# A change to a kernel

A Trainium2 kernel in Tile. Each change is traced through the code before it is run; then its result is given, and at the end why.

## The inputs

From the reference program:

~~~python
D_MODEL = 1024
BATCH = 1
SEQ = 1024
DEPTH = 1
HEAD_DIM = 64
NA_HEADS = 8
NA_WIDTH = NA_HEADS * HEAD_DIM
NA_KH = 8
NA_KW = 16
GRID_W = 64
SWA_Q_HEADS = 8
SWA_KV_HEADS = 2
SWA_WIDTH = SWA_Q_HEADS * HEAD_DIM
SWA_KV_WIDTH = SWA_KV_HEADS * HEAD_DIM
SWA_WINDOW = 128
SWA_BLOCK = 128
ROPE_THETA = 10000.0
MIX_WIDTH = NA_WIDTH + SWA_WIDTH
LN_EPS = 1e-5
MASK_VALUE = -1e30
SECTION_WIDTHS = (NA_WIDTH, NA_WIDTH, NA_WIDTH, NA_WIDTH, SWA_WIDTH, SWA_KV_WIDTH, SWA_KV_WIDTH, SWA_WIDTH)
IN_WIDTH = sum(SECTION_WIDTHS)
SPLIT_POINTS = tuple(sum(SECTION_WIDTHS[:i + 1]) for i in range(len(SECTION_WIDTHS) - 1))
DEEPNORM_ALPHA = (2.0 * DEPTH) ** 0.25
DEEPNORM_BETA = (8.0 * DEPTH) ** -0.25
kernel_name = "hymba_natten_swa_deepnorm_encoder"
_drawn_inputs = setup_inputs
def setup_inputs(seed: int = 0) -> dict:
    key = jax.random.key(seed)
    k_x, k_in, k_rpb, k_sink, k_out, k_g, k_b = jax.random.split(key, 7)
    x = jax.random.normal(k_x, (BATCH, SEQ, D_MODEL), jnp.float32)
    col_scale = jnp.concatenate([
        jnp.ones((2 * NA_WIDTH,), jnp.float32),
        jnp.full((NA_WIDTH,), DEEPNORM_BETA, jnp.float32),
        jnp.ones((NA_WIDTH + SWA_WIDTH + SWA_KV_WIDTH,), jnp.float32),
        jnp.full((SWA_KV_WIDTH,), DEEPNORM_BETA, jnp.float32),
        jnp.ones((SWA_WIDTH,), jnp.float32),
    ])
    w_in = jax.random.normal(k_in, (DEPTH, D_MODEL, IN_WIDTH), jnp.float32) * (D_MODEL ** -0.5) * col_scale
    rel_pos_bias = 0.02 * jax.random.normal(k_rpb, (DEPTH, NA_HEADS, 2 * NA_KH - 1, 2 * NA_KW - 1), jnp.float32)
    sink_logits = 0.5 * jax.random.normal(k_sink, (DEPTH, SWA_Q_HEADS), jnp.float32)
    w_out = jax.random.normal(k_out, (DEPTH, MIX_WIDTH, D_MODEL), jnp.float32) * (MIX_WIDTH ** -0.5) * DEEPNORM_BETA
    ln_gain = 1.0 + 0.02 * jax.random.normal(k_g, (DEPTH, D_MODEL), jnp.float32)
    ln_bias = 0.02 * jax.random.normal(k_b, (DEPTH, D_MODEL), jnp.float32)
    return {"x": x, "w_in": w_in, "rel_pos_bias": rel_pos_bias, "sink_logits": sink_logits,
            "w_out": w_out, "ln_gain": ln_gain, "ln_bias": ln_bias}
def setup_inputs(seed=0):
    import zlib
    import numpy as np
    out = dict(_drawn_inputs(seed))
    spreads = {}
    factors = {'rel_pos_bias': 64.0, 'sink_logits': 64.0, 'ln_gain': 7.316, 'ln_bias': 7.415}
    for name, (base, spread) in spreads.items():
        noise = np.random.default_rng([zlib.crc32(name.encode()), seed]).standard_normal(out[name].shape)
        drawn = base * np.exp(spread * noise) if base else spread * noise
        out[name] = __import__('jax').numpy.asarray(drawn.astype(out[name].dtype))
    for name, factor in factors.items():
        out[name] = (out[name] * factor).astype(out[name].dtype)
    return out
~~~

## The kernel

This version passes the check below. Parts that the changes do not touch are left out, as marked.

~~~python
from contextlib import ExitStack
import concourse.bass as bass
import concourse.tile as tile
from concourse import mybir
from concourse.masks import make_identity
F32 = mybir.dt.float32
F32R = mybir.dt.float32r
F16 = mybir.dt.float16
I32 = mybir.dt.int32
BF16 = mybir.dt.bfloat16
AF = mybir.ActivationFunctionType
ALU = mybir.AluOpType
S = 1024
# ... lines 14 to 23 left out
QSCALE = 2.0 ** -15
LTT, LPP, BH, ND, NA, NX, F1 = 1, 6, 9, 1, 1, 8, 0.2
NSPLIT, NP = 6, 2
# ... lines 27 to 30 left out
NR = 8
FILL = ORDER[NPRO:]
FILL_AT = [0, 8, 17, 25, 33, 41, 49, 57, 66, 74, 82, 90, 98, 106, 113, 121, 123.5, 126, 128, 131, 136]
ZTAG = {"z3": "zv", "zb3": "zc", "z2": "zs", "zb1": "zd", "zb2": "ze"}
KO = (2, 3, 4, 5, 6, 7, 0, 1)
X1_AT = ((0,), (1,), (2,), (3, 4), (5,), (6, 7), (), ())
# ... lines 37 to 49 stand in the diff
ROPE_PERM = list(range(0, 16)) + list(range(32, 48)) + list(range(16, 32)) + list(range(48, 64))
SWAP = list(range(16, 32)) + list(range(0, 16))
def hybrid_block(ctx, tc, xT, x, wt, wv, wo, bias, sink, gain, lbias, cos, sin, bmask, out):
    nc = tc.nc
    PS = bass.MemoryType.PSUM
    const = ctx.enter_context(tc.tile_pool(name="const", bufs=1))
    big = ctx.enter_context(tc.tile_pool(name="big", bufs=8))
    wp = ctx.enter_context(tc.tile_pool(name="wp", bufs=3))
    zp = ctx.enter_context(tc.tile_pool(name="zp", bufs=1))
    dram = ctx.enter_context(tc.tile_pool(name="dram", bufs=1, space=bass.MemoryType.DRAM))
    ps2 = ctx.enter_context(tc.tile_pool(name="ps2", bufs=2, space=PS))
    ps1 = ctx.enter_context(tc.tile_pool(name="ps1", bufs=1, space=PS))
    def bank(tag):
        bufs = {"pj": 2, "s": 4, "t": 2}[tag]
        return (ps1 if bufs == 1 else ps2).tile([128, 512], F32, tag=tag, name=f"ps_{tag}", bufs=bufs)
    vd = dram.tile([4, GW, ROWS, 4 * VE], F16, name="vd")
    td = dram.tile([4, 128, 4, 1024], F16, name="td")
    taken = [0]
    def big_tile(name, shape=(128, 2, 512), dt=F32R):
        n = taken[0]
        taken[0] += 1
        tag = "big" if n < 8 or 16 <= n < 24 or n >= 32 + NS else "big2"
        return big.tile(list(shape), dt, tag=tag, name=name)
    xh, xl, x16h, x16l = {}, {}, {}, {}
    for half in range(2):
        for k in range(KT):
            t = big_tile(f"x{half}{k}", dt=F32 if half else F32R)
# ... lines 77 to 80 left out
    identf = const.tile([128, 128], F32, name="identf")
    make_identity(nc, identf)
    vb = zp.tile([128, 8, 2, 2, HD], F16, tag="zv", name="vb", bufs=1)
    vsc = const.tile([128, 1], F32, name="vsc")
    vrs = const.tile([128, 1], F32, name="vrs")
    zc = const.tile([128, 3], F32, name="zc")
    zi = const.tile([128, 2], F32, name="zi")
    mc = const.tile([128, 1], F32, name="mc")
# ... lines 89 to 94 stand in the diff
    unit = const.tile([128, 2], F32, name="unit")
    runit = const.tile([128, 2], F32, name="runit")
    xrs, xsc, wvs = unit[:, 0:1], runit[:, 0:1], runit[:, 1:2]
    vdq = const.tile([128, 1], F32, name="vdq")
    NW = NPRO + 1
    wm = const.tile([128, 2 * NPRO + NS], F32, name="wm")
    wg = const.tile([128, NW], F32, name="wg")
    wsc = const.tile([128, NW], F32, name="wsc")
    inv = const.tile([128, NW], F32, name="inv")
    sg = const.tile([128, 3], F32, name="sg")
    rsg = const.tile([128, 1], F32, name="rsg")
    junk = zp.tile([128, 2048], BF16, tag="ze", name="junk", bufs=1)
    warm = const.tile([128, 128], F16, name="warm")
    nc.vector.memset(warm, 0.0)
    ones = const.tile([128, 128], BF16, name="ones")
    nc.vector.memset(ones, 2.0 ** -13)
    bm = const.tile([128, 384], F32, name="bm")
    sk = const.tile([128, 8], F32, name="sk")
    nsk = const.tile([128, 8], F32, name="nsk")
    raws, parts, tiles = {}, {}, {}
    def stk(kind):
        if kind == "q":
            return tiles["kq"].tile([128, S], F16, tag="qs", name="qs", bufs=4)
        return tiles["kq"].tile([128, S], F16, tag="ks", name="ks", bufs=8)
    ENG = ("act", "dve", "pool", "sp")
# ... lines 120 to 133 stand in the diff
            events.setdefault(ran[0] + after, []).append(op.emit)
# ... lines 135 to 141 stand in the diff
            d.step is not None and d.step + d.lag < clock["step"] + (same and op.prio == 0 and d.eng == "act") for d in op.deps)]
# ... lines 143 to 148 stand in the diff
                need(*op.deps)
                queues[op.eng].remove(op)
                op.emit()
    NH = 2 * len(ORDER)
    NL = NH - 2 * NR
    def w_load(m):
        if m < NL:
            raw = wp.tile([128, 4, 128], F32, tag="wr", name=f"wr{m}", bufs=5)
            nc.sync.dma_start(raw, wt[m // 2, m % 2])
            raws[m] = raw
    def w_split(m):
        if m >= NH:
            return
        def hi():
            h = wp.tile([128, 4, 128], F16, tag="wh", name=f"wh{m}", bufs=4)
            l = wp.tile([128, 4, 128], F16, tag="wl", name=f"wl{m}", bufs=4)
            parts[m] = (h, l)
            nc.scalar.activation(h, raws[m], AF.Copy, scale=scale)
        def lo():
            h, l = parts[m]
            raw = raws.pop(m)
            nc.gpsimd.tensor_scalar(raw, raw, scale, 1.0, op0=ALU.mult, op1=ALU.mult)
            nc.gpsimd.tensor_sub(l, raw, h)
# ... lines 172 to 178 stand in the diff
    w_ops, stk_ops, load_ops = {}, {}, {}
    def w_scan(m):
        nc.scalar.activation(junk[:, :512], raws[m].rearrange("p k c -> p (k c)"), AF.Abs, accum_out=wm[:, m:m + 1])
    def w_scale(n):
        g, v = wg[:, n:n + 1], inv[:, n:n + 1]
# ... lines 184 to 186 left out
        nc.vector.tensor_reduce(g, ps[:, :m], axis=mybir.AxisListType.X, op=ALU.add if n < NPRO else ALU.max)
        nc.vector.tensor_scalar_max(g, g, 2.0 ** -30)
        nc.vector.tensor_scalar(g.bitcast(I32), g.bitcast(I32), 0x7F800000, None, op0=ALU.bitwise_and)
        nc.vector.tensor_scalar(wsc[:, n:n + 1].bitcast(I32), g.bitcast(I32), 0x7F800000, None, op0=ALU.bitwise_xor)
        nc.vector.tensor_scalar(v, g, xrs, 0.5, op0=ALU.mult, op1=ALU.mult)
        nk, nq = ORDER.index("kb"), ORDER.index("qb0")
# ... lines 193 to 195 left out
        if n == NPRO:
            for i, (a, b) in enumerate(((nk, nq), (nk, NPRO), (NPRO, NPRO))):
                nc.vector.tensor_scalar(sg[:, i:i + 1], inv[:, a:a + 1], inv[:, b:b + 1], -0.125 / QSCALE ** 2,
                                        op0=ALU.mult, op1=ALU.mult)
            nc.vector.reciprocal(rsg, sg[:, 2:3])
            nc.vector.tensor_reduce(zi[:, 0:1], inv, axis=mybir.AxisListType.X, op=ALU.max)
            nc.vector.reciprocal(zi[:, 1:2], zi[:, 0:1])
            nc.vector.tensor_scalar_mul(zc[:, 0:1], zi[:, 1:2], MSCALE)
            for i, a in ((1, NPRO - 1), (2, NPRO)):
                nc.vector.tensor_scalar(zc[:, i:i + 1], inv[:, a:a + 1], zi[:, 1:2], 0.5 * MSCALE, op0=ALU.mult, op1=ALU.mult)
            nc.vector.tensor_scalar(mc, zi[:, 0:1], vsc, 0.5 / MSCALE, op0=ALU.mult, op1=ALU.mult)
# ... lines 207 to 211 left out
    def split_hl(h, l, src, scaled, eng):
        def hi():
            if scaled:
                nc.scalar.activation(h(), src, AF.Copy, scale=QSCALE)
            else:
                nc.scalar.copy(h(), src)
        def lo():
            if scaled:
                nc.vector.scalar_tensor_tensor(l(), src, QSCALE, h(), op0=ALU.mult, op1=ALU.subtract)
            else:
                (nc.gpsimd if eng == "pool" else nc.vector).tensor_sub(l(), src, h())
        return hi, lo
# ... lines 224 to 227 left out
    def taken_from(src, a, by_col):
        return src[a].rearrange("p (r c) -> p c r", c=GW) if by_col else src[a]
    def split_q(p, half, src, dep=None):
        col = dep is None
        ops = []
        prio = 0 if dep is None else 1
        eng = "pool" if dep and clock["step"] is not None else "dve"
        for j in range(2):
            a, o = slice(64 * j, 64 * j + 64), slice(64 - 64 * j, 128 - 64 * j)
            hi, lo = split_hl(lambda j=j, a=a: place(own("q", p, j), a, half, col),
                              lambda j=j, o=o: place(own("q", p, j), o, half, col),
                              taken_from(src, a, col), dep is None, eng)
            o1 = enq("act", hi, dep, prio=prio, after=28 if dep else 0)
            ops.append(enq(eng, lo, o1, prio=prio, after=32 if dep else 0))
            stk_ops.setdefault((p, j, half), []).append(ops[-1])
        return ops
    def split_k(p, half, src, dep=None):
        col = dep is None
        ops = []
        prio = 0 if dep is None else 1
        eng = "pool" if dep and clock["step"] is not None else "dve"
        for j in range(2):
            a, o = slice(64 * j, 64 * j + 64), slice(64 - 64 * j, 128 - 64 * j)
            hi, lo = split_hl(lambda j=j, a=a: place(own("kh", p, j), a, half, col),
                              lambda j=j, a=a: place(own("kl", p, j), a, half, col),
                              taken_from(src, a, col), dep is None, eng)
            def dup_(w, j=j, a=a, o=o):
                t = own(w, p, j)
                nc.gpsimd.tensor_copy(place(t, o, half, col), place(t, a, half, col))
# ... lines 257 to 264 stand in the diff
        live = clock["step"] is not None
        sl = slice(512 * half, 512 * half + 512)
        eng, mul = ("pool", nc.gpsimd) if live else ("dve", nc.vector)
        raw = tiles["ap"].tile([128, 1024], F32, tag="va", name="rp_raw", bufs=6)[:, :512]
        sw = tiles["ap"].tile([128, 1024], F32, tag="va", name="rp_sw", bufs=6)[:, :512]
        o1 = enq("act", lambda: nc.scalar.activation(raw, ps, AF.Copy, scale=QSCALE), prio=0)
        o2 = enq("dve", lambda: nc.vector.stream_shuffle(sw, raw, SWAP), o1, after=2)
        o3 = enq(eng, lambda: mul.tensor_mul(raw, raw, tiles["cos"][:, sl]), o2, after=3)
        o4 = enq(eng, lambda: mul.tensor_mul(sw, sw, tiles["sin"][:, sl]), o2, after=3)
        o5 = enq(eng, lambda: mul.tensor_add(raw, raw, sw), o3, o4, after=4)
        return raw, o1, o5
    def evac(name, half, ps):
# ... lines 277 to 279 left out
        n = ORDER.index(name)
        if kind in ("kb", "qb"):
            raw, o1, o5 = rope(ps, half)
            if kind == "kb":
                split_k("b", half, raw, o5)
            else:
                split_q(f"b{p}", half, raw, o5)
            return [o1]
# ... lines 288 to 291 left out
        e = 4 + p if kind == "zb" else p
        if half == 0:
            zt[e] = zslot(f"z{e}", ZTAG.get(name, "z"))
        if name in ORDER[:3]:
            nc.scalar.activation(zt[e][:, sl], ps, AF.Silu, scale=inv[:, n:n + 1])
            return []
        half_inv = invt[:, 0:1] if n < NPRO else invt[:, 1:2]
        o = enq("act", lambda: nc.scalar.activation(zt[e][:, sl], ps, AF.Tanh, scale=half_inv), prio=0)
        o2 = enq("dve", lambda: nc.vector.scalar_tensor_tensor(
            zt[e][:, sl], zt[e][:, sl], 1.0, ps, op0=ALU.add, op1=ALU.mult), o, prio=0)
        stk_ops.setdefault(name, []).append(o2)
        return [o2]
# ... lines 304 to 307 left out
    def new_group():
        if len(groups) >= 2:
            need(*groups[-2])
        return bank("pj")
    def project(name):
        n = ORDER.index(name)
        w_split(2 * n + 2)
        for half in range(2):
            ps = new_group()
            for k in range(KT):
# ... lines 318 to 328 left out
                for i, (a, b) in enumerate(((h, x16h), (h, x16l), (l, x16h))):
                    mv = b[half, k]
# ... lines 331 to 351 left out
    with ExitStack() as vctx:
        vp = vctx.enter_context(tc.tile_pool(name="vp", bufs=2))
# ... lines 354 to 357 left out
        for _ in range(26):
# ... lines 359 to 363 left out
        def load_x(half, k, cuts=(0, 512)):
            raw = xraw[k] = vp.tile([128, 512], F32, tag="xr", name="xraw", bufs=4)
# ... lines 366 to 374 left out
        def load_wv(k, cuts=(0, 640)):
            raw = wraw[k] = wv_stage(k)
# ... lines 377 to 426 left out
        AXX = mybir.AxisListType.X
        xm = const.tile([128, 16], F32, name="xm")
        def x_max(half, k):
            i = 8 * half + k
            nc.vector.tensor_reduce(xm[:, i:i + 1], xh[half, k] if half else xh[half, k].bitcast(F32), axis=AXX, op=ALU.max,
                                    apply_absolute_value=True)
# ... lines 433 to 437 left out
        def scales():
# ... lines 439 to 449 left out
            nc.vector.tensor_scalar(g2[:32].bitcast(I32), g2[:32].bitcast(I32), 0x7F800000, None, op0=ALU.bitwise_and)
# ... lines 451 to 454 left out
        wq = [t.bitcast(F16)[:, 640 * i:640 * i + 640] for t in wq for i in range(3)]
# ... lines 456 to 459 left out
        def wv_hi(k):
            nc.scalar.activation(wv16[k][0], wraw[k], AF.Copy, scale=wvs)
        def wv_lo(k):
            h, l = wv16[k]
            nc.vector.scalar_tensor_tensor(l, wraw.pop(k), wvs, h, op0=ALU.mult, op1=ALU.subtract)
# ... lines 465 to 469 left out
        def x16_part(half, k):
            raw = xh[1, k] if half else xraw.pop(k)
            if (half, k) not in x16h:
                for j in (k // 2,) if half else (2, 3, 0, 1):
                    t = big_tile(f"xf{half}{2 * j}", (128, 2, 2, 512), F16)
# ... lines 475 to 477 left out
            nc.scalar.activation(h, raw, AF.Copy, scale=xsc)
            nc.vector.scalar_tensor_tensor(l, raw, xsc, h, op0=ALU.mult, op1=ALU.subtract)
# ... lines 480 to 483 left out
        def v_out(ps, t, a, eng="act"):
            cs = slice(320 * a, 320 * a + 320)
            if t >= 4:
                nc.scalar.activation(v32[t][:, cs], ps[:, :320], AF.Copy, scale=vdq)
            else:
                (nc.scalar.copy if eng == "act" else nc.vector.tensor_copy)(v32[t][:, cs], ps[:, :320])
        def v_max(t):
            nc.vector.tensor_reduce(vm[:, t:t + 1], v32[t], axis=AXX, op=ALU.max, apply_absolute_value=True)
        scans = {}
        def wo_scan_load(k):
            for b, w in ((2 * k, "h"), (2 * k + 1, "l")):
                scans[b] = vw.tile([128, 512], F32, tag=f"wv{w}{k}", name=f"wos{b}")
# ... lines 496 to 515 stand in the diff
        first_tiles()
        interleave(load_x(0, 1), load_wv(1))
        for k in range(KT):
            if k + 2 < KT:
                gens = load_x(0, k + 2), load_wv(k + 2)
# ... lines 521 to 553 left out
        for i, eng in ((0, "act"), (2, "act"), (6, "dve"), (1, "dve"), (3, "act"), (7, "act")):
            v_out(banks[i], i // 2, i % 2, eng)
# ... lines 556 to 561 left out
        part = {i: bank(tags[i]) for i in (0, 1, 2, 3, 6, 7)}
# ... lines 563 to 608 left out
        def v_scale():
            nc.vector.tensor_reduce(vg, vm, axis=AXX, op=ALU.max)
            ps = bank("s")
            nc.tensor.transpose(ps[:, :128], vg.to_broadcast([128, 128]), identf)
            nc.vector.tensor_reduce(vg, ps[:, :128], axis=AXX, op=ALU.max)
            nc.vector.tensor_scalar_max(vg, vg, 2.0 ** -100)
            nc.vector.tensor_scalar(vg.bitcast(I32), vg.bitcast(I32), 0x7F800000, None, op0=ALU.bitwise_and)
# ... lines 616 to 619 left out
        def v_part(t):
            if t > 0:
                vt, v3 = vts.pop(t - 1)
                nc.vector.scalar_tensor_tensor(vt[:, :, 1, :HD], v3, vrs, vt[:, :, 0, :HD], op0=ALU.mult, op1=ALU.subtract)
# ... lines 624 to 628 left out
            if t < 8:
                vt = vp.tile([128, 10, 2, VE], F16, tag=("vt", "wvr")[t % 2], name=f"vt{t}", bufs=3)
                v3 = v32[t].rearrange("p (h e) -> p h e", e=HD)
                nc.gpsimd.memset(vt[:, 0:8, :, HD:VE], 1.0 / PSCALE)
                nc.scalar.activation(vt[:, :, 0, :HD], v3, AF.Copy, scale=vrs)
                vts[t] = vt, v3
        def sum_w(i):
# ... lines 636 to 639 left out
            if i not in (1, 4, 7):
                nc.scalar.activation(junk[:, :1024], t, AF.Abs, accum_out=wm[:, c:c + 1])
            else:
                nc.vector.tensor_reduce(wm[:, c:c + 1], t, axis=AXX, op=ALU.add, apply_absolute_value=True)
            sum_load(i + 4)
        def at(c, fn, *a):
            events.setdefault(c, []).append(lambda: fn(*a))
        at(16, v_scale)
        at(20, table_load, "cos", cos, "zc")
        at(20, table_load, "sin", sin, "zs")
        for t in range(9):
            at(30 + 8 * t, v_part, t)
        for i in range(NS):
            at(14 + 14 * i, sum_w, i)
# ... lines 654 to 667 stand in the diff
    def gather_v(p):
        t = va[p] = big_ap([128, 8, 4 * VE], F16, f"va{p}")
        bulk["last"] = bulk["step"]
        nc.sync.dma_start(t, vd[p].rearrange("(k c) r e -> (c r) k e", k=8))
    def unit_list():
        us = []
        for g in "ba":
            for p in range(4):
                for j in range(2):
                    for i in range(8):
                        us.append((g, p, j, i))
        return us
    units = unit_list()
    split = [ap.tile([128, 3, 2, 128], F16, name=f"split{i}", bufs=1) for i in range(NSPLIT)]
    sns = [ap.tile([128, 388], F32, name=f"sn{i}", bufs=1) for i in range(2)]
    for t in split:
        nc.gpsimd.memset(t, 0.0)
    LD = 7
    bulk = {"last": None, "step": None}
    st = {}
    on = {}
# ... lines 689 to 692 left out
    def stage_load(u, i):
        g, p, j, t = u
        if g == "a" and t == 0:
            bulk["last"] = clock["step"] + 1
            bt = big_ap([128, BWIN[3]], F32, "bias")
            nc.sync.dma_start(bt, bias[2 * p + j])
            ld = Op("sp", None, [], 1)
            ld.step = i
            op = enq("pool", lambda: nc.gpsimd.tensor_scalar(bt, bt, rsg, -1.0, op0=ALU.mult, op1=ALU.mult),
                     ld, prio=0)
            st["bias", p, j] = bt, op
    def stage_qk(u):
# ... lines 705 to 707 left out
        lo = max(t - 1, 0) * 128
        if g == "a":
            q = stks["q", p, j][:, 128 * t:128 * t + 128]
            sl = [stks[w, p, j][:, lo:lo + n] for w in ("kh", "kl")]
# ... lines 712 to 738 left out
    def stage_exp(u):
# ... lines 740 to 743 left out
        if k == 0 and u[0] == "b":
            st[units.index(u) // 4, "sm"] = ap.tile([128, 4], F32, tag="sm", name="sm", bufs=4)
# ... lines 746 to 748 left out
    def stage_tr(u):
        n, m = geom(u)
        pt = st.pop((u, "p"))
        hl = split[units.index(u) % NSPLIT]
        src = pt[:, :128 * m].rearrange("p (k c) -> p k c", c=128)
# ... lines 754 to 782 left out
    def stage_on(q):
        g, p, j, h = quad(q)
        ps = st.pop((q, "o"))
# ... lines 786 to 788 left out
        nc.vector.reciprocal(ri, o[:, :, HD] if g == "a" else st.pop((q, "sm")))
        if j == 0:
            on[g, p, h] = ap.tile([128, 4, 2, HD], F32, tag="on", name="on", bufs=2)
        nc.vector.tensor_mul(on[g, p, h][:, :, j, :], o[:, :, :HD], ri.unsqueeze(2).to_broadcast([128, 4, HD]))
    def stage_ot(q):
# ... lines 794 to 796 left out
        need(*stk_ops.get(f"zb{p}" if g == "b" else f"z{p}", ()))
        ps = bank("t")
        o = on.pop((g, p, h))
        for i in range(4):
            nc.tensor.transpose(ps[:, 128 * i:128 * i + 128], o[:, i].rearrange("p h e -> p (h e)"), identf)
        if g == "b":
            z = zt[4 + p][:, 512 * h:512 * h + 512]
            nc.vector.scalar_tensor_tensor(z, ps, z_col(4 + p), z, op0=ALU.mult, op1=ALU.mult)
        else:
            z = zt[p].rearrange("p (r c) -> p r c", c=GW)[:, :, 32 * h:32 * h + 32]
            nc.vector.scalar_tensor_tensor(z, ps.rearrange("p (c r) -> p r c", r=ROWS), z_col(p), z,
                                           op0=ALU.mult, op1=ALU.mult)
# ... lines 809 to 820 left out
    part, done = {}, {}
    LHS = {"q1": "A11", "q2": "A12", "q3": "S4", "p4": "A22", "q5": "S1", "q6": "S2", "q7": "S3"}
    RHS = {"q1": "B11", "q2": "B21", "q3": "B22", "p4": "T4", "q5": "T1", "q6": "T2", "q7": "T3"}
    ZL, ZH = slice(0, 512), slice(512, S)
    def pair_of(t, *keys):
        for n, key in enumerate(keys):
            part[key] = t[:, n, 0, :], t[:, n, 1, :]
    def t_prep(i):
        raw, hl = {}, {}
# ... lines 830 to 868 stand in the diff
            b_raw[n] = wp.tile([128, 512], F32, tag="wr", name=f"wob{n}", bufs=5)
            nc.sync.dma_start(b_raw[n], wo[i, :, b])
        load_ops["wo", n] = enq("sp", load, *deps)
# ... lines 872 to 885 stand in the diff
        done[key] = [b_ops[n]]
    def b_slot(n):
        if n % 2 == 0:
# ... lines 889 to 937 stand in the diff
    NU = len(units)
    def prod(name, t, ps, es=range(4), c=(0, 512)):
        o, w = c
        cs = slice(o, o + w)
        fresh = name in ("q1", "q2", "q5") or c != (0, 512)
        for i in es:
            a, b = (LHS[name], i), (RHS[name], i)
            need(*done.get(a, ()), *done.get(b, ()))
            (ah, al), (bh, bl) = part[a], part[b]
# ... lines 947 to 951 left out
    def out_head(ts, es, tag, name="q1"):
        for t in ts:
            if tag == "pj":
                obank[name, t] = new_group()
                groups.append([])
            elif tag is not None:
                obank[name, t] = bank(tag)
        for e in es:
            for t in ts:
                yield from prod(name, t, obank[name, t], [e])
    def final():
        actx.close()
        fp = ctx.enter_context(tc.tile_pool(name="fp", bufs=2, reuse_waits="tile"))
# ... lines 965 to 974 stand in the diff
                xrs[t] = fp.tile([128, D], F32, tag="xr", name="xr", bufs=NX)
                nc.sync.dma_start(xrs[t], x[t])
        def x_scale(t):
            nc.scalar.activation(xrs[t], xrs[t], AF.Copy, scale=ALPHA)
        def add(t, a, ps, minus, c=(0, 512), whole=False):
            o, w = c
            xv = xrs[t][:, 512 * a + o:512 * a + o + w]
            nc.vector.scalar_tensor_tensor(xv, ps[:, o:o + w], yc[:, minus:minus + 1], xv, op0=ALU.mult, op1=ALU.add)
            if whole:
                if t not in stats:
                    stats[t] = fp.tile([128, 8, 6], F32, name=f"stats{t}", bufs=1)
                b = 128 if t == 3 else 512
                for i in range(w // b):
                    nc.vector.bn_stats(stats[t][:, (512 * a + o) // b + i, :], xv[:, b * i:b * i + b])
        def row_stats(t):
            mv = fp.tile([128, 2], F32, tag="mv", name="mv")
            nc.vector.bn_aggr(mv, stats[t][:, :8 if t == 3 else 2, :])
# ... lines 992 to 1002 stand in the diff
            nc.gpsimd.tensor_mul(xrs[t][:, HP], xrs[t][:, HP], gb[:, HP])
        def norm_last(t):
            ts = slice(128 * t, 128 * t + 128)
            xr = xrs[t]
# ... lines 1007 to 1013 stand in the diff
            nc.tensor.matmul(pn[:, :WP], dr, xr[:, HP], start=False, stop=False)
            nc.tensor.matmul(pn[:, :WP], dn, gb[:, HP], start=False, stop=True)
            nc.vector.scalar_tensor_tensor(xr[:, H1], xr[:, H1], mv[:, 0:1], gb[:, H1], op0=ALU.subtract, op1=ALU.mult)
            nc.scalar.copy(xr[:, HP], pn[:, :WP])
            for h in (H0, H1):
                nc.vector.scalar_tensor_tensor(xr[:, h], xr[:, h], rstd, bb[:, h], op0=ALU.mult, op1=ALU.add)
                nc.sync.dma_start(out[ts, h], xr[:, h])
            nc.scalar.dma_start(out[ts, HP], xr[:, HP])
        def norm(t):
            ts = slice(128 * t, 128 * t + 128)
            xr = xrs[t]
            mv, sd = row_stats(t)
            rstd, nmr = row_scale(mv, sd)
            nc.scalar.activation(xr, xr, AF.Identity, bias=nmr, scale=rstd)
            for h in (slice(0, 512), slice(512, 1024)):
                nc.gpsimd.tensor_mul(xr[:, h], xr[:, h], gb[:, h])
                nc.gpsimd.tensor_add(xr[:, h], xr[:, h], bb[:, h])
# ... lines 1031 to 1044 stand in the diff
        def run(name, t, ps, *args):
            list(prod(name, t, ps, *args))
            return ps
        q, b = obank, [obank["q1", t] for t in range(4)]
        for name, t, tag in (("q2", 1, "t"), ("q2", 2, "t"), ("q5", 0, "s")):
            q[name, t] = bank(tag)
            run(name, t, q[name, t], range(3))
        add(0, 0, b[0], 0)
        add(0, 0, run("q2", 0, q["q2", 0], (3,)), 0, whole=True)
        add(4, 1, run("q5", 0, q["q5", 0], (3,)), 1)
        add(0, 1, run("q6", 0, b[0]), 0)
        for t in range(3):
            if t:
                q["q5", t] = bank("t")
                add(4 + t, 1, run("q5", t, q["q5", t]), 1)
            else:
                for n in (1, 2):
                    run("q2", n, q["q2", n], (3,))
                add(1, 0, b[1], 0)
                add(1, 0, q["q2", 1], 0, whole=True)
            add(4 + t, 1, run("q7", t, b[t]), 1, whole=True)
            if t == 0:
                add(2, 0, b[2], 0)
                add(2, 0, q["q2", 2], 0, whole=True)
            elif t == 1:
                add(3, 0, b[3], 0)
            add(t + 1, 1, run("q6", t + 1, b[t + 1]), 0)
            add(4 + t, 0, run("p4", t, b[t]), 1, whole=True)
            norm(4 + t)
            add(t, 1, run("q3", t, q["q5", t]), 0, whole=True)
            norm(t)
        ps = run("q5", 3, bank("s"))
        add(7, 1, ps, 1)
        add(3, 1, ps, 0)
        add(7, 1, run("q7", 3, b[3]), 1, whole=True)
        a = run("q2", 3, bank("pj"), range(2))
        add(7, 0, run("p4", 3, b[3]), 1, whole=True)
        add(3, 0, run("q2", 3, a, range(2, 4)), 0, whole=True)
# ... lines 1083 to 1086 left out
        for c, ps in cuts:
            ps = ps or bank("t" if c[0] == 256 else "s")
            add(3, 1, run("q3", 3, ps, range(4), c), 0, c, whole=True)
# ... lines 1090 to 1093 left out
    clock["step"] = 0
    for i in range(-LD, NU + LO):
# ... lines 1096 to 1099 left out
        clock["step"] = i
        per, h = divmod(i, 16)
        bulk["step"] = i
        if i == VA_AT:
            gather_v(0)
        if i in T_AT:
            t_prep(T_AT.index(i))
        if i in B_LD:
            n = B_LD.index(i)
            b_load(n, n // 2, 2 * (n % 2), w_ops.get(21 + n) if n < 5 else b_ops[n - 5])
        if i in B_AT:
            n = B_AT.index(i)
            b_split(n, (("B11", "B21")[n % 2], n // 2), lambda n=n: b_slot(n), "dve" if n % 2 else "pool")
        if i in L_LD:
            n = L_LD.index(i)
# ... lines 1115 to 1125 stand in the diff
            u = units[i]
            if u[0] == "b" and u[3] in (0, 4):
                need(*stk_ops[f"b{u[1]}", u[2], u[3] // 4])
            if u[0] == "a" and u[3] == 0:
                need(*stk_ops[u[1], u[2], 0], *stk_ops[u[1], u[2], 1])
# ... lines 1131 to 1134 left out
        elif i >= Q30:
# ... lines 1136 to 1140 left out
        if i > Z3_END:
            pop("dve", 1, 0)
        if 0 <= i - LT < NU:
            stage_tr(units[i - LT])
        pop("act", 1, 0)
        pump_to(i + F1)
        if 0 <= q < NU // 4:
            g, p, j, h = quad(q)
            if g == "a" and p < 3 and (j, h, m) == VA_STEP:
# ... lines 1150 to 1160 stand in the diff
    clock["step"] = None
    final()
    ordered.close()
def _host(inputs):
    import numpy as np
# ... lines 1166 to 1175 left out
    for p in range(4):
        r = np.arange(128 * p, 128 * p + 128)
        cols[f"q{p}"], cols[f"k{p}"], cols[f"z{p}"] = offs[0] + r, offs[1] + r, offs[3] + r
        cols[f"qb{p}"], cols[f"zb{p}"] = offs[4] + 128 * p + perm2, offs[7] + r
# ... lines 1180 to 1213 left out
def kernel(**inputs):
# ... lines 1215 to 1219 left out
    for name in _NAMES:
        a = host[name]
        arrays[f"in_{name}"] = a
        args.append(nc.dram_tensor(f"in_{name}", a.shape, mybir.dt.from_np(a.dtype), kind="ExternalInput").ap())
# ... lines 1224 to 1228 left out
~~~

## The check

Each version is built for the chip and then run in the instruction-level simulator with its race detector on. The run must end, and the outputs must be finite and agree with the reference within bounds. A version can fail by a data race, a semaphore race, a deadlock, NaN or inf, wrong values, a read of memory that it has not written, or a refusal by the build. The simulator fills memory that was never written with NaN and refuses most reads of bytes that still belong to an earlier tile. Tile gives a tile its slot at its first write; tiles of one tag take their slots in the order in which the code first writes them, while other ready work may be reordered; a deadlock over slots is found when the kernel is built. The race detector takes semaphore waits and drains, with what follows from them, as order. Queue order serves between TensorE's matmuls and transposes, except in the row-tile case below; on another engine it does not order a compute instruction's write after an earlier compute instruction's read, whatever the distance. It also counts as data races, when nothing orders them, two engines on one PSUM bank and 32-partition quadrant, reads included; two matmuls from different row tiles of one tiling mode into one bank and quadrant; and two Pool instructions in which different Q7 cores both read or both write the same 16 partitions, the cores being counted from each operand's start partition. A wait on an engine's compute instruction covers its earlier compute instructions. Most reads of SBUF or PSUM bytes last written under another tensor's name are refused, padding included.

## Change 1, to the kernel above

~~~diff
--- before.py
+++ after.py
@@ -37,13 +37,15 @@
 Z3_END = 119
 VA_AT = 50
 VA_STEP = (0, 1, 1)
-M_AT = [105, 112, 118, 120]
+M_AT = [97, 102, 107, 113]
 T_AT = [2, 27, 52, 77]
 B_LD = [36, 39, 42, 45, 48, 70, 78, 87]
 B_AT = [67, 71, 75, 79, 84, 88, 93, 98]
-L_LD = [112, 115, 118, 121]
-L_AT = [126, 128, 130, 132]
-H_AT = [122, 124, 126]
+L_LD = [97, 100, 103, 106]
+L_AT = [104, 106, 108, 110]
+H_AT = [115, 122, 126]
+H_POOL = ["A12 A22 s1 s2 S2 S4", "A12 A22 s1 s2", "A12 A22 s1 s2"]
+T_RD = [123, 125, 127, 129]
 WP = 256
 BWIN = (0, 256, 624, 880)
 VE = HD + 1
@@ -89,6 +91,7 @@
     wom = const.tile([128, 16], F32, name="wom")
     wog = const.tile([128, 1], F32, name="wog")
     wos = const.tile([128, 1], F32, name="wos")
+    wsn = const.tile([128, 2], F32, name="wsn")
     yc = const.tile([128, 2], F32, name="yc")
     invt = const.tile([128, 2], F32, name="invt")
     NT = len(ORDER)
@@ -120,14 +123,15 @@
     queues = {e: [] for e in ENG}
     clock = {"step": None}
     class Op:
-        def __init__(self, eng, fn, deps, prio):
+        def __init__(self, eng, fn, deps, prio, cost=0.75):
             self.eng, self.fn, self.deps, self.step = eng, fn, [d for d in deps if d is not None], None
+            self.cost = cost
             self.prio, self.born, self.lag = prio, clock["step"], 2 if eng == "sp" else 0
         def emit(self):
             self.fn()
             self.step = -1 if clock["step"] is None else clock["step"]
-    def enq(eng, fn, *deps, prio=1, after=0):
-        op = Op(eng, fn, deps, prio)
+    def enq(eng, fn, *deps, prio=1, after=0, cost=0.75):
+        op = Op(eng, fn, deps, prio, cost)
         if clock["step"] is not None:
             queues[eng].append(op)
         elif after:
@@ -135,7 +139,7 @@
         else:
             op.emit()
         return op
-    ran, events = [0], {}
+    ran, events, pool_at = [0], {}, [0]
     def pop(eng, n, top=1, same=False):
         q = queues[eng]
         ready = [op for op in q if op.prio <= top and all(
@@ -143,6 +147,8 @@
         for op in sorted(ready, key=lambda op: op.prio)[:n]:
             q.remove(op)
             op.emit()
+            if eng == "pool":
+                pool_at[0] = max(pool_at[0], clock["step"]) + op.cost
     def need(*ops):
         for op in ops:
             if op.step is None:
@@ -172,7 +178,7 @@
         g = min(m // 2, NPRO)
         scale = wsc[:, g:g + 1]
         o = enq("act", hi, load_ops.get(("w", m)), prio=0.5)
-        o = enq("pool", lo, o, prio=0.5)
+        o = enq("pool", lo, o, prio=0.5, cost=1.1)
         w_ops[m] = o
         if m + 5 < NL:
             load_ops["w", m + 5] = enq("sp", lambda: w_load(m + 5), o)
@@ -257,8 +263,8 @@
             o1 = enq("act", hi, dep, prio=prio, after=28 if dep else 0)
             o2 = enq(eng, lo, o1, prio=prio, after=32 if dep else 0)
             ops.append(o2)
-            dup = [enq("pool", lambda d=dup_: d("kh"), o1, after=32 if dep else 0),
-                   enq("pool", lambda d=dup_: d("kl"), o2, after=36 if dep else 0)]
+            dup = [enq("pool", lambda d=dup_: d("kh"), o1, after=32 if dep else 0, cost=0.4),
+                   enq("pool", lambda d=dup_: d("kl"), o2, after=36 if dep else 0, cost=0.4)]
             stk_ops.setdefault((p, j, half), []).extend(dup)
         return ops
     def rope(ps, half):
@@ -496,20 +502,11 @@
                 nc.sync.dma_start(scans[b], wo[b // 4, :, b % 4])
         def wo_scan(b):
             t, m = scans.pop(b), wom[:, b:b + 1]
-            if b % 3 == 2:
-                nc.scalar.activation(t, t, AF.Abs, accum_out=m)
-            else:
-                nc.vector.tensor_reduce(m, t, axis=AXX, op=ALU.add, apply_absolute_value=True)
-        def wo_scale():
+            nc.vector.tensor_reduce(m, t, axis=AXX, op=ALU.add, apply_absolute_value=True)
+        def wo_max():
             ps = bank("t")
             nc.tensor.matmul(ps[:, :16], ones, wom.bitcast(BF16)[:, 1::2], start=True, stop=True)
             nc.vector.tensor_reduce(wog, ps[:, :16], axis=AXX, op=ALU.max)
-            nc.vector.tensor_scalar_max(wog, wog, 2.0 ** -30)
-            nc.vector.tensor_scalar(wog.bitcast(I32), wog.bitcast(I32), 0x7F800000, None, op0=ALU.bitwise_and)
-            nc.vector.tensor_scalar(wos.bitcast(I32), wog.bitcast(I32), 0x7F800000, None, op0=ALU.bitwise_xor)
-            nc.vector.tensor_scalar_mul(wos, wos, 0.25)
-            for i in range(2):
-                nc.vector.tensor_scalar(yc[:, i:i + 1], wog, mc, (4.0, -4.0)[i], op0=ALU.mult, op1=ALU.mult)
         tags = ("pj", "pj", "s", "s", "t", "t", "s", "s")
         banks = [bank(t) for t in tags]
         ordered.enter_context(tc.manual_schedule())
@@ -654,14 +651,21 @@
         for b in range(16):
             at(18 + 5 * b, wo_scan, b)
         at(219, w_scale, NPRO)
-        at(225, wo_scale)
+        at(225, wo_max)
         fill.extend(project(n) for n in ORDER[:NPRO])
         run_to(100)
     rawp = ctx.enter_context(tc.tile_pool(name="rawp", bufs=1, reuse_waits="tile"))
     actx = ExitStack()
-    tiles["kq"] = actx.enter_context(tc.tile_pool(name="kq", bufs=4, reuse_waits="tile"))
+    tiles["kq"] = ctx.enter_context(tc.tile_pool(name="kq", bufs=4, reuse_waits="tile"))
     ap = actx.enter_context(tc.tile_pool(name="ap", bufs=3, reuse_waits="tile"))
     tiles["ap"] = ap
+    def wo_scale():
+        nc.vector.tensor_scalar_max(wog, wog, 2.0 ** -30)
+        nc.vector.tensor_scalar(wog.bitcast(I32), wog.bitcast(I32), 0x7F800000, None, op0=ALU.bitwise_and)
+        nc.vector.tensor_scalar(wos.bitcast(I32), wog.bitcast(I32), 0x7F800000, None, op0=ALU.bitwise_xor)
+        for i in range(2):
+            nc.vector.tensor_scalar_mul(wsn[:, i:i + 1], wos, (0.25, -0.25)[i])
+            nc.vector.tensor_scalar(yc[:, i:i + 1], wog, mc, (4.0, -4.0)[i], op0=ALU.mult, op1=ALU.mult)
     va = {}
     def big_ap(shape, dt, name):
         return ap.tile(shape, dt, tag="va", name=name, bufs=6)
@@ -830,39 +834,48 @@
         def load():
             raw[0] = rawp.tile([128, 4, 512], F32, tag="raw", name=f"wor{i}")
             nc.sync.dma_start(raw[0], wo[i])
-        def scale(b):
-            nc.gpsimd.tensor_scalar(raw[0][:, b], raw[0][:, b], wos, 1.0, op0=ALU.mult, op1=ALU.mult)
         def combine(o, fn, a, b):
             return lambda: getattr(nc.gpsimd, fn)(raw[0][:, o], raw[0][:, a], raw[0][:, b])
         def hi(n, b):
             if n % 2 == 0:
                 hl[0] = rawp.tile([128, 2, 2, 512], F16, tag="hl", name=f"wohl{i}{n}")
-            nc.scalar.copy(hl[0][:, n % 2, 0], raw[0][:, b])
+            nc.scalar.activation(hl[0][:, n % 2, 0], raw[0][:, b], AF.Copy, scale=wsn[:, n // 3:n // 3 + 1])
         def lo(n, b, eng):
-            eng.tensor_sub(hl[0][:, n % 2, 1], raw[0][:, b], hl[0][:, n % 2, 0])
+            t, c, (h, l) = raw[0][:, b], wsn[:, n // 3:n // 3 + 1], (hl[0][:, n % 2, j] for j in range(2))
+            if eng == "dve":
+                nc.vector.scalar_tensor_tensor(l, t, c, h, op0=ALU.mult, op1=ALU.subtract)
+            else:
+                nc.gpsimd.tensor_scalar(t, t, c, 1.0, op0=ALU.mult, op1=ALU.mult)
+                nc.gpsimd.tensor_sub(l, t, h)
         def store(n):
             nc.sync.dma_start(td[i, :, n:n + 2], hl[0].rearrange("p b i c -> p b (i c)"))
         ld = enq("sp", load, *t_last)
-        s = [enq("pool", lambda b=b: scale(b), ld) for b in (0, 1, 3, 2)]
-        t1 = enq("pool", combine(0, "tensor_sub", 0, 1), *s[:2])
-        t3 = enq("pool", combine(1, "tensor_sub", 3, 1), t1, s[2])
-        h1 = enq("act", lambda: hi(0, 0), t1)
-        h3 = enq("act", lambda: hi(1, 1), t3, h1)
-        l1 = enq("pool", lambda: lo(0, 0, nc.gpsimd), h1)
-        l3 = enq("dve", lambda: lo(1, 1, nc.vector), h3)
+        kw = dict(prio=2)
+        t1 = enq("pool", combine(0, "tensor_sub", 0, 1), ld, **kw)
+        t3 = enq("pool", combine(1, "tensor_sub", 3, 1), t1, **kw)
+        h1 = enq("act", lambda: hi(0, 0), t1, **kw)
+        h3 = enq("act", lambda: hi(1, 1), t3, h1, **kw)
+        t2 = enq("pool", combine(3, "tensor_add", 0, 3), t3, **kw)
+        t4 = enq("pool", combine(2, "tensor_sub", 3, 2), t2, **kw)
+        l1 = enq("pool", lambda: lo(0, 0, "pool"), h1, t2, cost=1.1, **kw)
+        l3 = enq("dve", lambda: lo(1, 1, "dve"), h3, **kw)
         w1 = enq("sp", lambda: store(0), l1, l3)
-        t2 = enq("pool", combine(3, "tensor_add", 0, 3), t3)
-        t4 = enq("pool", combine(2, "tensor_sub", 3, 2), t2, s[3])
-        h4 = enq("act", lambda: hi(2, 2), t4, w1)
-        h2 = enq("act", lambda: hi(3, 3), h4)
-        l4 = enq("dve", lambda: lo(2, 2, nc.vector), h4)
-        l2 = enq("pool", lambda: lo(3, 3, nc.gpsimd), h2)
+        h4 = enq("act", lambda: hi(2, 2), t4, w1, **kw)
+        h2 = enq("act", lambda: hi(3, 3), h4, **kw)
+        l4 = enq("dve", lambda: lo(2, 2, "dve"), h4, **kw)
+        l2 = enq("dve", lambda: lo(3, 3, "dve"), h2, **kw)
         t_last[:] = [enq("sp", lambda: store(2), l4, l2)]
     t_last, t_read = [], {}
     def t_load(n, name):
         t = tiles["fp"].tile([128, 4, 2, 512], F16, name=name, bufs=1)
         nc.sync.dma_start(t.rearrange("p i h c -> p i (h c)"), td[:, :, n].rearrange("i p c -> p i c"))
         pair_of(t, *[(name, i) for i in range(4)])
+    def t_soon(n, name, j):
+        def load():
+            t = big_tile(f"{name}{j}", (128, 2, 2, 512), F16)
+            nc.sync.dma_start(t.rearrange("p i h c -> p i (h c)"), td[2 * j:2 * j + 2, :, n].rearrange("i p c -> p i c"))
+            pair_of(t, (name, 2 * j), (name, 2 * j + 1))
+        load_ops[name, j] = enq("sp", load, *t_last)
     b_raw, b_ops = {}, {}
     def b_load(n, i, b, *deps):
         def load():
@@ -872,14 +885,14 @@
     def b_split(n, key, slot, eng, *deps):
         def hi():
             slot()
-            nc.scalar.activation(part[key][0], b_raw[n], AF.Copy, scale=wos)
+            nc.scalar.activation(part[key][0], b_raw[n], AF.Copy, scale=wsn[:, 0:1])
         def lo():
             h, l = part[key]
             raw = b_raw.pop(n)
             if eng == "dve":
-                nc.vector.scalar_tensor_tensor(l, raw, wos, h, op0=ALU.mult, op1=ALU.subtract)
+                nc.vector.scalar_tensor_tensor(l, raw, wsn[:, 0:1], h, op0=ALU.mult, op1=ALU.subtract)
             else:
-                nc.gpsimd.tensor_scalar(raw, raw, wos, 1.0, op0=ALU.mult, op1=ALU.mult)
+                nc.gpsimd.tensor_scalar(raw, raw, wsn[:, 0:1], 1.0, op0=ALU.mult, op1=ALU.mult)
                 nc.gpsimd.tensor_sub(l, raw, h)
         o = enq("act", hi, load_ops["wo", n], *deps)
         b_ops[n] = enq(eng, lo, o)
@@ -889,49 +902,47 @@
             pair_of(big_tile(f"wob{n // 2}", (128, 2, 2, 512), F16), ("B11", n // 2), ("B21", n // 2))
     def l_slot(i):
         if i == 0:
+            need(*t_last)
             pair_of(rawp.tile([128, 4, 2, 512], F16, tag="raw", name="wo22"), *[("B22", n) for n in range(4)])
     def m_split(key, src, eng, *deps):
         h, l = part[key]
         o = enq("act", lambda: nc.scalar.copy(h, src), *deps)
         done[key] = [enq(eng, lambda: getattr(nc, {"pool": "gpsimd", "dve": "vector"}[eng]).tensor_sub(l, src, h), o)]
         return o, done[key][0]
-    sums3 = []
     def m_queue(i):
         z = zt[4 + i]
         pair_of(big_tile(f"mb{i}", (128, 2, 2, 512), F16), ("A11", i), ("S3", i))
-        if i == 0:
-            need(*t_last)
-            sums3.append(rawp.tile([128, 4, 512], F32, tag="raw", name="s3"))
-        t = sums3[0][:, i]
-        m_split(("A11", i), z[:, ZL], "pool")
-        o = enq("pool", lambda: nc.gpsimd.tensor_add(t, z[:, ZL], z[:, ZH]))
-        m_split(("S3", i), t, "pool", o)
-    def m_rest(i):
+        _, l = m_split(("A11", i), z[:, ZL], "pool")
+        o = m_sum[i] = enq("pool", lambda: nc.gpsimd.tensor_add(z[:, ZL], z[:, ZL], z[:, ZH]), l)
+        m_split(("S3", i), z[:, ZL], "pool", o)
+    m_sum, spare = {}, {}
+    def m_tile(key):
+        if key[1] in (0, 3) or key in (("S2", 2), ("S4", 2)):
+            t = tiles["kq"].tile([128, 2, 512], F16, tag="qs" if key[0] in ("A12", "A22") else "ks",
+                                 name="{}_{}".format(*key), bufs=4 if key[0] in ("A12", "A22") else 8)
+            part[key] = t[:, 0], t[:, 1]
+        else:
+            n = ("A12", "A22", "S1", "S2", "S4").index(key[0]) + (5 if key[1] == 2 else 0)
+            if n % 2 == 0:
+                spare[0] = big_tile(f"ma{n}", (128, 2, 2, 512), F16)
+            part[key] = spare[0][:, n % 2, 0], spare[0][:, n % 2, 1]
+    def m_rest(i, pool="A12 A22 s1 s2"):
         zb, za = zt[4 + i], zt[i]
-        last = i == 3
-        if last:
-            a, c = (tiles["fp"].tile([128, 2, 2, 512], F16, name=n, bufs=1) for n in ("ma3", "ms3"))
-            f = tiles["fp"].tile([128, 1, 2, 512], F16, name="mf3", bufs=1)
-            pair_of(f, ("S4", 3))
-        else:
-            a, c = (big_tile(f"{n}{i}", (128, 2, 2, 512), F16) for n in ("ma", "ms"))
-            if i == 0:
-                pair_of(big_tile("mf0", (128, 2, 2, 512), F16), ("S4", 0), ("S4", 1))
-            elif i == 2:
-                pair_of(big_tile("mf2", (128, 2, 2, 512), F16), ("S4", 2))
-        pair_of(a, ("A12", i), ("A22", i))
-        pair_of(c, ("S1", i), ("S2", i))
-        deps = done["A11", i] + done["S3", i] if not last else []
-        add = ("dve", nc.vector) if last else ("pool", nc.gpsimd)
-        s1 = enq(add[0], lambda: add[1].tensor_add(zb[:, ZH], zb[:, ZH], za[:, ZH]), *deps)
-        h12, l12 = m_split(("A12", i), za[:, ZL], "dve" if last else "pool")
-        h22, l22 = m_split(("A22", i), za[:, ZH], "pool")
-        s2 = enq("dve", lambda: nc.vector.scalar_tensor_tensor(
-            zb[:, ZL], zb[:, ZH], -1.0, zb[:, ZL], op0=ALU.mult, op1=ALU.subtract), s1)
-        m_split(("S1", i), zb[:, ZH], "dve", s1)
-        s4 = enq("dve", lambda: nc.vector.tensor_sub(za[:, ZL], za[:, ZL], zb[:, ZL]), s2, l12)
-        m_split(("S2", i), zb[:, ZL], "pool", s2)
-        m_split(("S4", i), za[:, ZL], "dve", s4)
+        pool = pool.split()
+        def sum_of(n, t, a, *deps):
+            e, eng = ("pool", nc.gpsimd) if n in pool else ("dve", nc.vector)
+            return enq(e, lambda: eng.tensor_add(t, t, a), *deps)
+        def cut_of(n, src, *deps):
+            m_tile((n, i))
+            return m_split((n, i), src, "pool" if n in pool else "dve", *deps)
+        s1 = sum_of("s1", zb[:, ZH], za[:, ZH], m_sum[i])
+        _, l12 = cut_of("A12", za[:, ZL])
+        cut_of("A22", za[:, ZH])
+        s2 = sum_of("s2", zb[:, ZL], za[:, ZH], *done["S3", i])
+        cut_of("S1", zb[:, ZH], s1)
+        s4 = sum_of("s4", za[:, ZL], zb[:, ZL], s2, l12)
+        cut_of("S2", zb[:, ZL], s2)
+        cut_of("S4", za[:, ZL], s4)
     LT, LP = LTT, LPP
     LO = LP + 4
     Q30 = LP + 3 + 4 * (len(units) // 4 - 2)
@@ -965,10 +976,8 @@
         eps = fp.tile([128, 1], F32, name="eps", bufs=1)
         nc.vector.memset(eps, EPS)
         tiles["fp"] = fp
-        t_load(3, "T2")
-        t_load(0, "T1")
         xrs, stats = {}, {}
-        order = [4, 0, 1, 2, 5, 6, 3, 7]
+        order = [0, 4, 1, 2, 5, 3, 6, 7]
         def x_load():
             if order:
                 t = order.pop(0)
@@ -992,11 +1001,11 @@
             sd = fp.tile([128, 1], F32, tag="sd", name="sd")
             nc.scalar.activation(sd, mv[:, 1:2], AF.Sqrt, bias=eps)
             return mv, sd
-        def row_scale(mv, sd):
+        def row_scale(mv, sd, last=False):
             rstd = fp.tile([128, 1], F32, tag="rstd", name="rstd")
             nc.vector.reciprocal(rstd, sd)
             nmr = fp.tile([128, 1], F32, tag="nmr", name="nmr")
-            nc.vector.scalar_tensor_tensor(nmr, mv[:, 0:1], -1.0, rstd, op0=ALU.mult, op1=ALU.mult)
+            (nc.vector if last else nc.gpsimd).tensor_scalar(nmr, mv[:, 0:1], rstd, -1.0, op0=ALU.mult, op1=ALU.mult)
             return rstd, nmr
         HP, H0, H1 = slice(0, WP), slice(WP, WP + 256), slice(WP + 256, 1024)
         def norm_ahead(t):
@@ -1007,7 +1016,7 @@
             nc.tensor.matmul(pn[:, :WP], identf, bb[:, HP], start=True, stop=False)
             mv, sd = row_stats(t)
             nc.vector.scalar_tensor_tensor(xr[:, H0], xr[:, H0], mv[:, 0:1], gb[:, H0], op0=ALU.subtract, op1=ALU.mult)
-            rstd, nmr = row_scale(mv, sd)
+            rstd, nmr = row_scale(mv, sd, True)
             dr, dn = (fp.tile([128, 128], F32, name=n, bufs=1) for n in ("dr", "dn"))
             nc.scalar.activation(dr, identf, AF.Copy, scale=rstd)
             nc.scalar.activation(dn, identf, AF.Copy, scale=nmr)
@@ -1031,14 +1040,15 @@
                 nc.sync.dma_start(out[ts, h], xr[:, h])
         x_load()
         x_load()
-        m_rest(3)
+        m_rest(3, "A22 S4")
         for t in list(xrs):
             x_scale(t)
         t_load(1, "T3")
-        t_load(2, "T4")
         for t in order[:]:
             x_load()
             x_scale(t)
+            if t == 2:
+                t_load(2, "T4")
         gb, bb = zslot("gb"), zslot("bb")
         nc.sync.dma_start(gb, gain.partition_broadcast(128))
         nc.sync.dma_start(bb, lbias.partition_broadcast(128))
@@ -1115,11 +1125,16 @@
             b_load(8 + n, n, 3, b_ops[3 + n])
         if i in L_AT:
             n = L_AT.index(i)
-            b_split(8 + n, ("B22", n), lambda n=n: l_slot(n), "pool", *[o for e in range(4) for o in done["S3", e]])
+            b_split(8 + n, ("B22", n), lambda n=n: l_slot(n), "pool", *t_last)
+        if i == 1:
+            ws_op = enq("dve", wo_scale)
         if i in M_AT:
             m_queue(M_AT.index(i))
         if i in H_AT:
-            m_rest(H_AT.index(i))
+            m_rest(H_AT.index(i), H_POOL[H_AT.index(i)])
+        if i in T_RD:
+            n = T_RD.index(i)
+            t_soon(*((0, "T1"), (3, "T2"))[n // 2], n % 2)
         if bulk["last"] != i or (queues["sp"] and i - queues["sp"][0].born > 2):
             pop("sp", 1 if i < 118 else 3)
         if i < NU:
@@ -1150,11 +1165,13 @@
                 gather_v(p + 1)
         if m == 1 and 0 <= q < NU // 4:
             stage_on(q)
-        pop("dve", ND if i < M_AT[1] else 2, same=True)
+        pop("dve", ND if i < 112 else 2, 2, same=True)
         if i < NU:
             stage_exp(units[i])
-        pop("act", NA if i < M_AT[0] and len(queues["act"]) < 5 else 2)
+        pop("act", NA if i < 105 and len(queues["act"]) < 5 else 2, 2)
         pop("pool", NP)
+        if pool_at[0] < i + 0.5:
+            pop("pool", 1, 2)
         pump_to(i + 1)
     pump(10 ** 6)
     need(*[op for q in queues.values() for op in q])
~~~

### Trace

1. Hunks in order.
- Step lists: `M_AT`, `L_LD`, `L_AT`, `H_AT[0]` and `H_AT[1]` come earlier; `H_POOL` and `T_RD` are new.
- `wsn` [128,2] F32 joins const.
- `Op`, `enq` and `pop` gain a cost and a Pool clock, `pool_at`.
- `wo_scan` uses the vector engine only. `wo_scale` splits into `wo_max` (event 225) and a later `wo_scale`.
- The `kq` pool moves from `actx` to `ctx`.
- `t_prep` leaves `raw` unscaled, scales inside hi/lo by `wsn`, and uses prio 2.
- `t_soon` loads T1 and T2 into big tiles.
- `b_split` scales by `wsn[:, 0:1]`; `l_slot` needs `t_last`.
- `m_queue` sums in place and the `s3` tile goes. `m_rest` uses `m_tile` and new formulas.
- `final` has no T1/T2 loads, a new `order`, T4 later, and `nmr` on gpsimd except in `norm_last`.
- The loop queues `wo_scale` at i=1 and pops prio 2.

2. Algebra, since `s2` has changed. Call the inputs zbL, zbH, zaL, zaH. The old code made S3 = zbL+zbH, S1 = zbH+zaH, S2 = -S1-zbL, and S4 = zaL-S2 = zaL+zbL+zbH+zaH. The new code has zb[ZL] = zbL+zbH after `m_sum`. `s2` then adds za[ZH], giving zbL+zbH+zaH, the old S2 negated. `s4` adds that to zaL, giving the old S4. So q6 = S2·T2 needs a negated T2. In `hi(n, b)` the scale is `wsn[:, n // 3:n // 3 + 1]`; only n=3 gives column 1, which is -0.25·wos. n=3 is block 3, which holds t2, and T2 is loaded with index 3 (`(3, "T2")`). The signs close. T1, T3, T4 (n=0,1,2) and the B blocks keep +0.25.

3. Is anything scaled twice or read after scaling in `t_prep`? `wos` itself is no longer multiplied by 0.25, and all visible users moved to `wsn`. The Pool `lo` writes block 0 in place: `nc.gpsimd.tensor_scalar(t, t, c, 1.0, ...)`. The later user of unscaled block 0 is t2 (0+3), and `l1` has `h1, t2` as deps. t1 is earlier still, and t4 reads 3 and 2. `l3`, `l4` and `l2` use scalar_tensor_tensor and leave `raw` alone. Nothing uses block 0 after `l1`.

4. Does the second `hl` tile arrive too early? `hi(2, 2)` rebinds `hl[0]`, and `h4` depends on `w1`, which depends on `l1` and `l3`. So store(0) has been emitted before the rebinding. The next `ld` depends on `*t_last`, the store of blocks 2 and 3, behind which lie all accesses to `raw`. One buffer each suffices.

5. Is `wsn` written before its first read? `ws_op` is named as a dep nowhere, so the emission steps decide. It enters the dve queue at i=1 with prio 1. `t_prep(0)` enters at i=2. Its `ld` is emitted at 2 at the earliest; the sp lag of 2 requires `d.step + 2 < clock`, so t1 waits for step 5 and h1 for step 6. t1 also has prio 2, behind all other ready Pool work and behind `pool_at`. Dve pops at least one ready op per step at 1 to 6, before act in the step: six chances. Ahead of it can stand only prio-0 ops, such as the two `lo` of each finished half of a q/k projection or the one of a z half, and older prio-1 ops. A projection takes about eight steps in `FILL_AT` (0, 8, 17), so about four to six ops is a high estimate. `wo_scale` precedes h1 with a small margin.

6. Is `wog` ready by then? `wo_max` is event 225 and `mc` is made at 219; the pump lines that run them are left out. `wsc[:, NPRO]`, also made at 219, is needed by `w_split` of the first fill projection, which places 219 near the loop start or earlier. The placing of 225 before step 1 cannot be read from the printed lines; the old Pool scaling of `t_prep(0)` needed it by about step 5.

7. Slots of `kq`. `m_tile` gives [128,2,512] F16 = 2048 bytes, equal to [128,1024] F16. qs has 4 slots: A12_0 and A22_0 from step 115 take those of p=2, last read by unit 111. A12_3 and A22_3 come in `final`, after p=3. ks has 8: S1_0, S2_0, S4_0 and S2_2 use the four of p=2; S4_2, from step 126, uses one of p=3 j=0, whose last score unit is 119. The last three belong to i=3 in `final`. That is 8 in all, and no slot waits for a reader that comes later.

8. Big tiles. i=1 counts n=0..4: ma0, ma2, ma4. i=2 has A12 with n=5, the odd half of ma4, still in `spare[0]`; then ma6 with n=6,7. Four tiles, plus two T1 and two T2, make 8. The old code made ma, ms and mf tiles: 3+2+3 = 8. The total is unchanged, and their first writes still come at 122 or later, after `Z3_END` 119. `wob` and `mb` keep their eight numbers before them.

9. Space after `actx.close()`. kq stays: 12·2048 = 24576 bytes. fp loses T1 and T2 (2·8192), ma3 and ms3 (2·4096) and mf3 (2048): 26624 bytes. The `final` total falls by about 2 KiB, less the small `wsn`. ap is the only pool left in `actx` and was opened last, so closing it keeps stack order.

10. In-place sums. In `m_queue`, A11's hi and lo precede `m_sum` through `l`. S3's split follows it. `s1` overwrites zbH after `m_sum[i]`; `s2` overwrites zbL after `done["S3", i]`; `s4` overwrites zaL after `l12`. SWA gating finishes within LO=10 steps of unit 63, well before 97. za for i=2 has its last unit at 111, gated by about 121, before 126.

11. `l_slot(0)` calls `need(*t_last)` inside an act emission. Could it remove an op from the snapshot that `pop` walks? The hi op already has `*t_last` among its deps, so they have been emitted and the call does nothing. `raw` then passes to wo22, 4·2·512·2 = 8192 bytes, equal to the F32 tile. L loads 8 to 11 wait for b_ops 3 to 6, matching five wr buffers.

12. T reads: `td[2 * j:2 * j + 2, :, n]` gives p × 2 × 1024, matching the tile's p i (h c). The loads depend on the last store. The drain `need(*[op for q in queues.values() for op in q])` emits them before q5 and q6 in `final`.

13. Operands: gpsimd `tensor_scalar` with a [128,1] pointer and -1.0 is all in SBUF; the Trainium skill's PSUM page forbids only PSUM to that engine. The nmr value is mean·rstd·(-1), as before. In `final` the clock is None, so `m_rest(3)` emits in code order with its deps already done. T4 is loaded before p4 uses it.

14. Weighing: no certain fault. Signs, slots, bytes and in-place order all close. The riskiest new access is the act read of `wsn` in `hi(0, 0)`, ordered by emission only: `if i == 1:` before `T_AT` 2, plus the sp lag and prio 2. The left-out pumping of event 225 is the remaining doubt. The forecast is a pass.

Verdict before the run: it passes the check (chance of passing: 82 in 100).

### Result

The version passed the check.

## Why change 1 passed

A near version deadlocked:

~~~text
DeadlockException: Deadlock detected!
Tile T21_5608 (needed by I-5609, InstDMACopy from kernel.py::875) is waiting for a slot of tag 'big' of pool 'big' (bufs=8); all of that tag's slots are held by T10_5602, T11_5604, T20_5606, ma0_5289, ma2_5290, ma4_5291, ma6_5399, ma8_5400.
If the tiles on a line above must be live at the same time, raise bufs= for their tag or give some of them another tag.
  line 1241, in kernel: with tile.TileContext(nc, schedule_with_timeline_sim=True) as tc, ExitStack() as ctx:
~~~

From that version to this one (the hunks that bear on the fault; 6 others are left out):

~~~diff
--- before.py
+++ after.py
@@ -917,5 +918,5 @@
     m_sum, spare = {}, {}
     def m_tile(key):
-        if key[1] in (0, 3) or key == ("S4", 2):
+        if key[1] in (0, 3) or key in (("S2", 2), ("S4", 2)):
             t = tiles["kq"].tile([128, 2, 512], F16, tag="qs" if key[0] in ("A12", "A22") else "ks",
                                  name="{}_{}".format(*key), bufs=4 if key[0] in ("A12", "A22") else 8)
~~~

The tightest place is the `big` tag. Its 8 slots must hold T1 and T2 (two tiles each, from `t_soon`) together with the `ma` tiles of `m_tile`, and the products in `final` read them all.

The line that keeps this right is `if key[1] in (0, 3) or key in (("S2", 2), ("S4", 2)):`. i=1 fills n=0 to 4: `ma0`, `ma2` and half of `ma4`. At i=2, A12 (n=5) takes the other half, and A22 and S1 (n=6, 7) fill `ma6`. That is 4+2+2 = 8. S2_2 goes to `ks`, which then receives S1, S2 and S4 of i=0 and of i=3, plus S2_2 and S4_2: 8 tiles for 8 buffers.

The near version sent only `("S4", 2)` away, so S2_2 (n=8) opened `ma8`: five tiles plus four make nine. The message lists exactly `ma0`, `ma2`, `ma4`, `ma6`, `ma8`, `T10`, `T11`, `T20` as holders, with `T21` waiting. Those holders are released only after products in `final`, and q6 there needs T2 complete. The slot count comes from the code and the message. The build stopped, so that version gave no program.

On a chip. No chip run of this version is shown, and a pass in the simulator leaves that open.

The trace in hindsight. Step 8 decided it: "Four tiles, plus two T1 and two T2, make 8" is the count that the near version broke, and step 7's eight `ks` tiles complete it. Step 8's "ma, ms and mf tiles: 3+2+3 = 8" holds as the old count for i=0, 1 and 2 in turn; by name it is 3 `ma`, 3 `ms` and 2 `mf` (`mf0`, `mf2`), the same 8. Steps 5 and 6 rested on left-out lines: the four to six dve ops ahead of `wo_scale` are an estimate, and the pumping of event 225 is not printed. Step 7's assignment of slots by p also leans on left-out lines. The pass settles these doubts for the checker.

To carry over. When tiles that must all live until the final products move between pools, count every tile of each tag that is live together, halves of shared tiles included, against `bufs`, in both the pool they leave and the pool they join.
